# A change to a kernel

A Trainium2 kernel in Tile. Each change is traced through the code before it is run; then its result is given, and at the end why.

## The inputs

From the reference program:

~~~python
D_MODEL = 1024
BATCH = 1
SEQ = 256
DEPTH = 2
GRID_W = 64
CTX_LEN = 256
N_MIXERS = 2
N_MLA_LAYERS = (DEPTH + 1) // 2
N_GDN_LAYERS = DEPTH // 2
DEEPNORM_ALPHA = (2.0 * DEPTH) ** 0.25
DEEPNORM_BETA = (8.0 * DEPTH) ** -0.25
N_MOD = 6
LN_EPS = 1e-5
RMS_EPS = 1e-6
MLA_HEADS = D_MODEL // 128
MLA_Q_RANK = D_MODEL // 2
MLA_KV_RANK = D_MODEL // 4
MLA_NOPE = 128
MLA_ROPE = 64
MLA_V = 128
MLA_IN_W = MLA_Q_RANK + MLA_KV_RANK + MLA_ROPE
MLA_SCALE = (MLA_NOPE + MLA_ROPE) ** -0.5
Q_BLOCK = 128
ROPE_THETA = 10000.0
GDN_K_HEADS = D_MODEL // 128
GDN_V_HEADS = 2 * GDN_K_HEADS
GDN_DK = 128
GDN_DV = 128
GDN_KW = GDN_K_HEADS * GDN_DK
GDN_VW = GDN_V_HEADS * GDN_DV
GDN_QKV_W = 2 * GDN_KW + GDN_VW
GDN_IN_W = GDN_QKV_W + GDN_VW + 4 * GDN_V_HEADS
GDN_CONV = 5
CHUNK = 64
D_FF = int(math.ceil(8 * D_MODEL / 3 / 256)) * 256
kernel_name = 'hybrid_mla_gdn_dit_prefix_trunk'
_drawn_inputs = setup_inputs
def setup_inputs(seed: int = 0) -> dict:
    key = jax.random.key(seed)
    ks = jax.random.split(key, 24)
    f32 = jnp.float32
    def nrm(i, shape, std=1.0):
        return std * jax.random.normal(ks[i], shape, f32)
    D = D_MODEL
    nA, nB = N_MLA_LAYERS, N_GDN_LAYERS
    a_log = jnp.log(jax.random.uniform(ks[20], (nB, 2, GDN_V_HEADS), f32, 1.0, 16.0))
    dt = jnp.exp(jax.random.uniform(ks[21], (nB, 2, GDN_V_HEADS), f32, math.log(1e-3), math.log(1e-1)))
    dt_bias = dt + jnp.log(-jnp.expm1(-dt))
    return {
        'x': nrm(0, (BATCH, SEQ, D)),
        'c': nrm(1, (BATCH, D)),
        'ctx': nrm(2, (BATCH, CTX_LEN, D)),
        'c_ctx': nrm(3, (D,)),
        'w_mod': nrm(4, (DEPTH, D, N_MOD * D), D ** -0.5),
        'b_mod': nrm(5, (DEPTH, N_MOD * D), 0.01),
        'ln1_g': 1.0 + nrm(6, (DEPTH, D), 0.02),
        'ln1_b': nrm(7, (DEPTH, D), 0.01),
        'ln2_g': 1.0 + nrm(8, (DEPTH, D), 0.02),
        'ln2_b': nrm(9, (DEPTH, D), 0.01),
        'w_ffn_in': nrm(10, (DEPTH, D, 2 * D_FF), D ** -0.5),
        'w_ffn_out': nrm(11, (DEPTH, D_FF, D), DEEPNORM_BETA * D_FF ** -0.5),
        'mla_w_in': nrm(12, (nA, D, MLA_IN_W), D ** -0.5),
        'mla_q_norm': 1.0 + nrm(13, (nA, MLA_Q_RANK), 0.02),
        'mla_kv_norm': 1.0 + nrm(14, (nA, MLA_KV_RANK), 0.02),
        'mla_w_q_up': nrm(15, (nA, MLA_Q_RANK, MLA_HEADS * (MLA_NOPE + MLA_ROPE)), MLA_Q_RANK ** -0.5),
        'mla_w_kv_up': nrm(16, (nA, MLA_KV_RANK, MLA_HEADS * (MLA_NOPE + MLA_V)), MLA_KV_RANK ** -0.5),
        'mla_w_out': nrm(17, (nA, MLA_HEADS * MLA_V, D), DEEPNORM_BETA * (MLA_HEADS * MLA_V) ** -0.5),
        'gdn_w_in': nrm(18, (nB, D, GDN_IN_W), D ** -0.5),
        'gdn_conv': nrm(19, (nB, GDN_CONV, GDN_QKV_W), GDN_CONV ** -0.5),
        'gdn_a_log': a_log,
        'gdn_dt_bias': dt_bias,
        'gdn_norm': 1.0 + nrm(22, (nB, GDN_DV), 0.02),
        'gdn_w_out': nrm(23, (nB, GDN_VW, D), DEEPNORM_BETA * GDN_VW ** -0.5),
    }
def setup_inputs(seed=0):
    import zlib
    import numpy as np
    out = dict(_drawn_inputs(seed))
    spreads = {}
    factors = {'b_mod': 6.295,
     'ln1_b': 4.061,
     'ln2_b': 3.783,
     'mla_q_norm': 8.0,
     'mla_kv_norm': 8.0,
     'gdn_norm': 8.0}
    for name, (base, spread) in spreads.items():
        noise = np.random.default_rng([zlib.crc32(name.encode()), seed]).standard_normal(out[name].shape)
        drawn = base * np.exp(spread * noise) if base else spread * noise
        out[name] = jnp.asarray(drawn.astype(out[name].dtype))
    for name, factor in factors.items():
        out[name] = (out[name] * factor).astype(out[name].dtype)
    return out
~~~

## The kernel

This version passes the check below. Parts that the changes do not touch are left out, as marked.

~~~python
from collections import deque
from contextlib import ExitStack, nullcontext
import concourse.bass as bass
import concourse.tile as tile
from concourse import mybir
from concourse._compat import with_exitstack
F32 = mybir.dt.float32
F32R = mybir.dt.float32r
I32 = mybir.dt.int32
AF = mybir.ActivationFunctionType
ALU = mybir.AluOpType
AX = mybir.AxisListType.X
PSUM = bass.MemoryType.PSUM
P = 128
D = 1024
NB = D // P
TS = 256
T = 2 * TS
# ... lines 19 to 22 left out
RMS_EPS = 1e-6
# ... lines 24 to 32 left out
PC_BMOD = _take(96)
# ... lines 34 to 40 left out
NPAR = _off
# ... lines 42 to 50 left out
GC_CEN = _take(2 * P)
GC_AFT = _take(2 * P)
GC_MASK = _take(2 * P)
GC_CMASK = _take(64)
# ... lines 55 to 72 stand in the diff
def tile_trunk(ctx: ExitStack, tc: tile.TileContext, xT, params, consts, gconsts, wmod, w0, w1, out):
    nc = tc.nc
    V, S, G, PE = nc.vector, nc.scalar, nc.gpsimd, nc.tensor
    cp = ctx.enter_context(tc.tile_pool(name="cp", bufs=1))
    bp = ctx.enter_context(tc.tile_pool(name="bp", bufs=1))
    dr = ctx.enter_context(tc.tile_pool(name="dr", bufs=1, space=bass.MemoryType.DRAM))
    env = {}
    def open_pool(st, name, bufs=1, **kw):
        return st.enter_context(tc.tile_pool(name=name, bufs=bufs, reuse_waits="tile", **kw))
    def open_psum(st, name, **tags):
        env["ps"] = open_pool(st, name, space=PSUM)
        env["tags"] = tags
    def bank(name="bank", tag="bank"):
        tags = env["tags"]
        if tag not in tags:
            tag = "bank" if "bank" in tags else "pj"
        return env["ps"].tile([P, 512], F32, name=name, tag=tag, bufs=tags[tag])
    def after(ins):
        return nullcontext() if ins is None else tc.issue_after(ins.ins)
    par = cp.tile([P, NPAR], F32, name="par")
# ... lines 93 to 101 stand in the diff
            self.ready, self.raw, self.cur, self.pos = deque(), None, None, 4
        def fetch(self):
            i, half = divmod(self.next, 2)
            self.next += 1
            wp = env["wp"]
            if half == 0:
                self.raw = wp.tile([P, 1024], F32, name="raw", tag="raw", bufs=env["raw"])
                nc.sync.dma_start(out=self.raw, in_=self.dram[i])
            src = self.raw[:, 512 * half:512 * half + 512]
            hi = wp.tile([P, 512], F32R, name="whi", tag="whi")
            lo = wp.tile([P, 512], F32R, name="wlo", tag="wlo")
            E = G if i % env["pool_lo"] == 1 else V
            with tc.high_priority(SPLIT_FIRST):
# ... lines 115 to 123 stand in the diff
        def take(self, n=1):
            if self.pos >= 4:
                self.prefetch()
                self.cur, self.pos = self.ready.popleft(), 0
# ... lines 128 to 130 left out
    def mm3(ps_ap, a, b, first, last, **kw):
        PE.matmul(ps_ap, a[0], b[0], start=first, stop=False, **kw)
        PE.matmul(ps_ap, a[0], b[1], start=False, stop=False, **kw)
        return PE.matmul(ps_ap, a[1], b[0], start=False, stop=last, **kw)
# ... lines 135 to 143 stand in the diff
        n = len(rhs)
        for k, r in enumerate(rhs):
            for p in ps_aps:
                mm3(p, st.take(), r, k == 0, k == n - 1)
    def rsqrt8(src, f, eps, n, pool):
        t = pool.tile([P, n], F32, name="rs_t", tag=f"rs_t{n}", bufs=1)
        y = pool.tile([P, n], F32, name="rs_y", tag=f"rs_y{n}", bufs=2)
        a = src
        if f is not None:
            a = pool.tile([P, n], F32, name="rs_a", tag=f"rs_a{n}", bufs=1)
            V.tensor_scalar(a, src, f, eps, op0=ALU.mult, op1=ALU.add)
        V.tensor_scalar(y.bitcast(I32), a.bitcast(I32), -0.5, MAGIC, op0=ALU.mult, op1=ALU.add)
# ... lines 156 to 163 stand in the diff
        for i, sq in enumerate(sqs):
            for t in range(n // P):
                with after(first):
# ... lines 167 to 173 stand in the diff
            sl = slice(t * P, t * P + P)
            V.tensor_scalar(dg[:, sl], ident, y[:, t:t + 1], -float(D) / 8, op0=ALU.mult, op1=ALU.mult)
            PE.matmul(bc[:, sl], o_mean, dg[:, sl], start=True, stop=True)
        return bc[:, 0:n]
    sc = cp.tile([P, 16], F32, name="sc")
    cst = cp.tile([P, NB, 32], F32, name="cst")
# ... lines 180 to 183 left out
    S.activation(sc, craw, AF.Tanh, scale=0.5)
    V.scalar_tensor_tensor(sc, sc, 1.0, craw, op0=ALU.add, op1=ALU.mult)
    V.tensor_scalar(cst[:, :, 0:2], sc.rearrange("p (k s) -> p k s", s=2), 0.5, None, op0=ALU.mult)
    modv = [cp.tile([P, 48, 2], F32, name=f"modv{l}") for l in range(2)]
    env["mods"] = deque()
    def mod_part(l, js, i):
        pool, tag, bufs, tag2, bufs2, ptag = env["mraw"]
        e, half = divmod(i, 2)
        w = pool.tile([P, 1024], F32, name="mraw", tag=tag, bufs=bufs)
        nc.sync.dma_start(out=w, in_=wmod[l, js[e], half])
        if i == 0:
            env["mps"] = bank("modps", ptag)
        p = env["mps"]
        for b in range(4):
            PE.matmul(p[32 * b:32 * b + 32, e * TS:e * TS + TS], cst[:, 4 * half + b], w[:, b * TS:b * TS + TS],
                      start=half == 0, stop=half == 1, tile_position=(0, 32 * b))
        if i < 3:
            return
        m = pool.tile([P, 2 * TS], F32, name="modsb", tag=tag2, bufs=bufs2)
        S.activation(m, p, AF.Copy)
        for t in range(4):
            PE.matmul(p[:, 2 * t:2 * t + 2], m[:, t * P:t * P + P], fold, start=True, stop=True)
        for e, j in enumerate(js):
            o = PC_BMOD + l * 48 + 2 * j
            V.tensor_tensor(modv[l][:, 2 * j:2 * j + 2], p[:, 4 * e:4 * e + 4].rearrange("p (m s) -> p m s", m=2),
                            par[:, o:o + 2].unsqueeze(2).to_broadcast([P, 2, 2]), op=ALU.add)
# ... lines 210 to 222 stand in the diff
        o = PC_LN + l * 32 + i * 8
        return par[:, o:o + 8]
    def tok(s):
        return slice(s * TS, s * TS + TS)
# ... lines 227 to 230 left out
    def ln_mod(l, g, b, lm, c_shift, c_scale):
        s1 = cp.tile([P, 8, 2], F32, name="ln1s", tag="ln1s")
        A = cp.tile([P, 8, 2], F32, name="lnA", tag="lnA")
        B = cp.tile([P, 8, 2], F32, name="lnB", tag="lnB")
        V.tensor_scalar(s1, mod(lm, c_scale), 1.0, None, op0=ALU.add)
        V.tensor_tensor(A, s1, lnp(l, g).unsqueeze(2).to_broadcast([P, 8, 2]), op=ALU.mult)
        V.tensor_tensor(B, s1, lnp(l, b).unsqueeze(2).to_broadcast([P, 8, 2]), op=ALU.mult)
        V.tensor_tensor(B, B, mod(lm, c_shift), op=ALU.add)
        return A, B
    class Residual:
        def __init__(self, r, n, pool, base, quick=False):
# ... lines 242 to 245 left out
            sq = self.pool.tile([P, self.n], F32, name="lnsq", tag="lnsq", bufs=2)
            S.activation(sq, self.r[:, m], AF.Square)
            return sq
        def count(self, j, x, last):
            nt = self.n // P
            if self.st is None:
                self.st = bank("lnstat", env["lntags"][0])
            for t in range(nt):
                with after(self.first):
                    ins = PE.matmul(self.st[:, j * nt + t:j * nt + t + 1], x[:, t * P:t * P + P], o_mean[:, 0:1],
                                    start=self.first is None, stop=last, skip_group_check=True)
                self.first = self.first or ins
        def add(self, p, g, m, streams, first, final):
            r = self.r
            base = self.base if first else r
            for i, s in enumerate(streams):
                V.scalar_tensor_tensor(r[:, m, tok(i)], p[:, tok(i)], g[:, m, s:s + 1], base[:, m, tok(i)], op0=ALU.mult, op1=ALU.add)
            if not final:
                return
            if m == 0:
                mp = bank("lnshift", env["lntags"][1])
                PE.matmul(mp[:, :self.n], o_mean, r[:, 0], start=True, stop=True)
                S.activation(self.shift, mp[:, :self.n], AF.Copy, scale=float(NB))
                V.tensor_tensor(r[:, 0], r[:, 0], self.shift, op=ALU.subtract)
                V.tensor_tensor(base[:, 1:NB], base[:, 1:NB], self.shift.unsqueeze(1).to_broadcast([P, NB - 1, self.n]), op=ALU.subtract)
            if m == 1:
                self.E.tensor_tensor(self.sum, r[:, 0], r[:, 1], op=ALU.add)
                V.tensor_tensor(self.sqs, self.square(0), self.square(1), op=ALU.add)
            elif 1 < m < NB - 1:
# ... lines 275 to 321 stand in the diff
        return [(u[0][:, k, sl], u[1][:, k, sl]) for k in range(n)]
    def mla(st, banks, pool, hp):
        ckv = (pool.tile([P, 2, T], F32R, name="ckvh"), pool.tile([P, 2, T], F32R, name="ckvl"))
        cq2 = hp.tile([P, 8, T], F32R, name="cq", tag="r")
# ... lines 326 to 332 left out
            return pool.tile([P, 2, T], F32, name="A", tag="A", bufs=10)
# ... lines 334 to 342 left out
            def squares():
                for m in range(n):
                    sq = pool.tile([P, T], F32, name="lrsq", tag="lrsq", bufs=2)
                    S.activation(sq, raws[m // 2][:, m % 2], AF.Square)
                    yield sq
# ... lines 348 to 419 left out
                        mx = pool.tile([P, 1], F32, name="mx", tag="mx", bufs=4)
# ... lines 421 to 446 left out
    def swiglu(st, up, n, res, g, streams, pool, nparts):
        k = NFF // nparts
        for q in range(nparts):
# ... lines 450 to 463 left out
                V.tensor_tensor(sg, sg, pu, op=ALU.mult)
                split(sg, hid[0][:, f], hid[1][:, f])
            hp_ = parts(hid, k, slice(0, n))
            for m in range(NB):
# ... lines 468 to 474 stand in the diff
        upl = parts(u, NB, tok(1))
        def tl(shape, tag, bufs=1, dt=F32):
            return pool.tile(list(shape), dt, name=tag, tag=tag, bufs=bufs)
        mask = tl([P, 2, P], "mask")
# ... lines 479 to 489 left out
        XA = [tl([P, 8, 64], f"XA{i}") for i in range(2)]
        def big():
            return tl([P, 1024], "N", NBUF)
        b1, b2, b3 = big(), big(), big()
# ... lines 494 to 501 left out
        tp = bank("batp", "tp")
# ... lines 503 to 513 left out
        V.tensor_scalar(flat(beta), flat(beta), 1.0, None, op0=ALU.add)
        V.reciprocal(flat(beta), flat(beta))
        S.activation(e, yv, AF.Abs)
        S.activation(e, e, AF.Exp, scale=-1.0)
        V.tensor_scalar(s_, e, 2.0, None, op0=ALU.add)
        V.reciprocal(s_, s_)
        V.tensor_tensor(s_, s_, e, op=ALU.mult)
        V.tensor_tensor(s2, s_, s_, op=ALU.mult)
# ... lines 522 to 524 left out
        V.scalar_tensor_tensor(q_, q_, 1.0, s_, op0=ALU.add, op1=ALU.mult)
        V.tensor_scalar(q_, q_, 2.0, None, op0=ALU.mult)
        V.scalar_tensor_tensor(q_, yv, 0.0, q_, op0=ALU.max, op1=ALU.add)
# ... lines 528 to 545 left out
        tp = bank("gccT", "av")
# ... lines 547 to 552 left out
        def proj_bank(name):
            early[0] += 1
            return bank(name, ("pj", "ch", "pj", "ch", "ch")[early[0] % 5] if early[2] else "pj")
# ... lines 556 to 558 left out
        def conv(p, fb, ns, dst):
            n = ns * TS
            def v3(t):
                return t[:, 0:n].rearrange("p (s t) -> p s t", s=ns)
            pad = pads[npad[0] % 4][:, 0:ns]
            npad[0] += 1
            S.activation(pad[:, :, 2:2 + TS], p.rearrange("p (s t) -> p s t", s=ns), AF.Copy)
            at, th = tl([P, T], "acc", 2), v3(tl([P, T], "th", 2))
            acc = v3(at)
            def w(k):
                return cw[:, k, fb:fb + 1]
            S.activation(acc, pad[:, :, 0:TS], AF.Copy, scale=w(0))
            S.activation(th, pad[:, :, 4:4 + TS], AF.Copy, scale=w(4))
            G.tensor_tensor(acc, acc, th, op=ALU.add)
            for k in (1, 2, 3):
                V.scalar_tensor_tensor(acc, pad[:, :, k:k + TS], w(k), acc, op0=ALU.mult, op1=ALU.add)
            S.activation(th, acc, AF.Tanh)
            dst = th if dst is None else v3(dst)
            V.scalar_tensor_tensor(dst, th, 1.0, acc, op0=ALU.add, op1=ALU.mult)
            return dst.rearrange("p s t -> p (s t)"), at
        def squares(xs, dst):
            x, sq = xs
            n = x.shape[1]
            sq = sq[:, 0:n]
            S.activation(sq, x, AF.Square)
            p = turn_bank("ssq")
            for c in range(n // P):
                PE.matmul(p[:, c:c + 1], sq[:, c * P:c * P + P], o_one[:, 0:1], start=True, stop=True)
# ... lines 587 to 594 stand in the diff
                else:
# ... lines 596 to 620 stand in the diff
            s = groups[g]
            Dd = tl([P, 32, 32], "m")
            for b in range(4):
                nc.sync.dma_start(out=Dd[32 * b:32 * b + 32],
# ... lines 625 to 631 left out
            kk = tl([P, 8, 32], "kkc")
# ... lines 633 to 637 left out
            G.tensor_tensor(Dd, Dd, s["bh"].rearrange("p d k c e -> p (d k c e)").unsqueeze(2).to_broadcast([P, 32, 32]), op=ALU.mult)
# ... lines 639 to 661 left out
        def values(n):
# ... lines 663 to 669 left out
            for e_ in range(2):
                p = proj_bank("v")
                linear(st, p, up)
                vt_, _ = conv(p, 16 + 2 * n + e_, 2, None)
                tp = turn_bank("vt")
# ... lines 675 to 679 left out
        def decays(n):
            g, k = n // 2, n % 2
            s = groups[g]
            KT, QT, bh = s["KT"][:, k], s["QT"][:, k], s["bh"][:, :, k]
            N = []
            for d in range(2):
                n4 = big().rearrange("p (q t) -> p q t", q=8)
                nc.sync.dma_start(out=n4, in_=gdr[g, d, 8 * k:8 * k + 8].partition_broadcast(P))
                N.append(n4)
            for d in range(2):
                for i in range(0, 8, 4):
                    nv = N[d][:, i:i + 4]
# ... lines 692 to 705 stand in the diff
            for d in range(2):
                for q in range(8):
                    x = N[d][:, q]
                    V.scalar_tensor_tensor(x, kk[:, q // 2 * P:q // 2 * P + P], bh[:, d, q // 2, q % 2:q % 2 + 1], x, op0=ALU.mult, op1=ALU.mult)
            units.setdefault(n, {}).update(N=N, at=at)
        def invert(n):
            g, k = n // 2, n % 2
            yb, xb_ = tl([P, 2, 8, 32], "yb", 2), tl([P, 2, 8, 32], "xb", 2)
# ... lines 714 to 717 left out
            N, X = units[n]["N"], XA[n % 2]
            if n < 2:
                G.memset(X, 0.0)
            B = [slice(32 * b, 32 * b + 32) for b in range(4)]
            H = [slice(0, 64), slice(64, 128)]
            tb = ((0, 1, 2, 3), (3, 2, 1, 0))
            for b in range(4):
                place(X[B[b], :, B[b % 2]], xb_[B[b], b // 2])
            def qv(p, n):
                return p[:, 0:8 * n].rearrange("p (q i) -> p q i", q=8)
            p = qv(bank("T32", "inv"), 32)
            for q in range(8):
                for d in range(2):
                    for a, b in (tb[d][0:2], tb[d][2:4]):
                        PE.matmul(p[B[b], q], N[d][B[a], q, B[b]], xb_[B[a], d, q], start=True, stop=True, tile_position=(32 * a, 32 * b))
            t = tl([P, 8, 32], "t32", 2)
            S.activation(t, p, AF.Copy, scale=-1.0)
            for d in range(2):
# ... lines 736 to 751 stand in the diff
                    PE.matmul(p[H[1 - d], q], N[d][H[d], q, H[1 - d]], X[H[d], q], start=True, stop=True, tile_position=(64 * d, 64 - 64 * d))
            t = tl([P, 8, 64], "t64", 2)
            S.activation(t, p, AF.Copy, scale=-1.0)
            p = qv(bank("Y64", "inv"), 64)
# ... lines 756 to 760 left out
        def scan(n):
            g, k = n // 2, n % 2
            s, un = groups[g], units[n]
            N, at, Kt, Vt = un["N"], un["at"], un["Kt"], un["Vt"]
            KT, QT, bh, bd = s["KT"][:, k], s["QT"][:, k], s["bh"][:, :, k], s["bd"][:, :, k]
# ... lines 766 to 768 left out
            av = avb.rearrange("p (c e n) -> p c e n", c=2, e=2)
            opened = None
            order = ((0, 1, 2, 3), (1, 0, 3, 2))
            for t in range(4):
                for d in range(2):
                    c = order[d][t]
                    cs = slice(c * P, c * P + P)
                    Sk = Sm[d].rearrange("p e n -> p (e n)")
                    rr = Vt[:, c]
                    def tkn(x, e_):
                        return x[:, d, n, c, e_:e_ + 1]
# ... lines 780 to 804 stand in the diff
                        for e_ in range(2):
                            S.activation(w[:, e_], pw[:, e_ * P:e_ * P + P], AF.Copy, scale=bh[:, d, c, e_:e_ + 1])
                        for e_ in range(2):
                            with after(opened):
                                ins = PE.matmul(av[:, c - 2, e_], at[:, d, c - 2, e_], w[:, e_],
# ... lines 810 to 821 left out
        def finish(ns):
            s, k0, nu = groups[ns[0] // 2], ns[0] % 2, len(ns)
            ss = tl([P, 2, 4], "oss", 2)[:, 0:nu]
            for k, n in enumerate(ns):
                o = units[n]["o"].rearrange("p c e n -> p (c e) n")
                for a in range(4):
                    S.activation(tl([P, P], "osq"), o[:, a], AF.Square, accum_out=ss[:, k, a:a + 1])
# ... lines 829 to 835 stand in the diff
            for k, n in enumerate(ns):
                o = units[n]["o"]
                ov = o.rearrange("p c e n -> p (c e) n")
                V.tensor_tensor(ov, ov, fac[:, k].unsqueeze(2).to_broadcast([P, 4, P]), op=ALU.mult)
                zt = tl([P, 2, TS], "zt", 2)
                nc.sync.dma_start(out=zt, in_=zdr[:, 2 * n:2 * n + 2])
                tp = bank("oT", "tp" if n in (4, 5) else "ch")
                for e_ in range(2):
                    for c in range(2):
                        PE.transpose(tp[:, e_ * TS + c * P:e_ * TS + c * P + P], o[:, c, e_], ident)
                zf = zt.rearrange("p a t -> p (a t)")
                V.scalar_tensor_tensor(zf, tp, gn, zf, op0=ALU.mult, op1=ALU.mult)
                if n < 6:
# ... lines 849 to 865 stand in the diff
            for i in range(2):
                with after(ins):
                    ins = linear(st, p[:, i * TS:i * TS + TS], upl)
            th, zt = tl([P, T], "th", 2), tl([P, 2, TS], "zt", 2)
# ... lines 870 to 872 left out
        y, ob = [], []
        def output(i):
            if i == 0:
                y.extend(new_u((P, 16, TS)))
                ob.extend([bank("out", t), None] for t in ("pj", "pj", "tp", "inv"))
            for n in range(*(OUT_PARTS[i] if i < 2 else (0, 0)), 2):
                yz = tl([P, 2, TS], "zt", 2)
# ... lines 880 to 901 stand in the diff
    open_psum(pa, "ps0", lr=7, md=1)
    banks = [bank("lr", "lr") for _ in range(7)]
    with tc.tile_pool(name="xin", bufs=1, reuse_waits="tile") as xp:
        x0 = xp.tile([P, NB, T], F32, name="x0")
        mods_in(xp, 8)
        u = new_u()
        A = cp.tile([P, 8, 2], F32, name="lnA", tag="lnA")
# ... lines 909 to 935 left out
    ln = open_pool(l0, "ln0")
    h = hp.tile([P, NB, T], F32, name="h")
    nc.sync.dma_start(out=h, in_=xT)
    g = gate(0, 2)
# ... lines 940 to 961 stand in the diff
        env["wp"], env["ahead"], env["pool_lo"], env["raw"] = wp1, 4, 2, 3
        st1.prefetch()
        env.update(old)
    env["last"] = next_layer
    with tc.tile_pool(name="ffn0", bufs=1, reuse_waits="tile") as pool:
        swiglu(st0, parts(u), T, res, g, (0, 1), pool, 2)
# ... lines 968 to 977 stand in the diff
    linears(st1, head, parts(u))
# ... lines 979 to 985 stand in the diff
    h = rp.tile([P, NB, TS], F32, name="h1")
    nc.sync.dma_start(out=h, in_=hl)
# ... lines 988 to 1000 stand in the diff
    env["lntags"] = ("bank", "bank")
    g = gate(1, 5)
    res = Residual(rp.tile([P, NB, TS], F32, name="r1", tag="r1"), TS, rp, h)
# ... lines 1004 to 1013 stand in the diff
            nc.sync.dma_start(out=out[:, fb - 1:fb + 1], in_=res.r[:, fb - 1:fb + 1])
    pd.close()
    l1.close()
def _blk(w, k, m):
# ... lines 1018 to 1049 left out
    return L + _ffn_blocks(ffn_in, ffn_out, 2)
def _layer1_blocks(np, wi, w_out, ffn_in, ffn_out):
    L = []
    for k in range(8):
        L += [np.concatenate([wi[k * P:(k + 1) * P, 6144:6208], np.zeros((P, 64), np.float32)], axis=1), _blk(wi, k, 8), _blk(wi, k, 9)]
# ... lines 1055 to 1061 stand in the diff
            ms += [32 + 2 * i, 33 + 2 * i]
    for m in ms:
        L += [_blk(wi, k, m) for k in range(8)]
    for k0, k1 in OUT_PARTS:
# ... lines 1066 to 1081 left out
    inv = np.float32(10000.0) ** (-(np.float32(2.0) * np.arange(f, dtype=np.float32)) / np.float32(32.0))
# ... lines 1083 to 1099 left out
        at = slice(d * P, d * P + P)
# ... lines 1101 to 1112 left out
    par = np.zeros((P, NPAR), np.float32)
# ... lines 1114 to 1132 left out
_OUT = (P, NB, TS)
def kernel(**inputs):
# ... lines 1135 to 1142 left out
    for name, a in given.items():
        arrays[f"in_{name}_dram"] = a
        args.append(nc.dram_tensor(f"in_{name}_dram", a.shape, _mybir.dt.from_np(a.dtype), kind="ExternalInput").ap())
    args.append(nc.dram_tensor("out_0_dram", _OUT, _mybir.dt.from_np(np.dtype("float32")), kind="ExternalOutput").ap())
# ... lines 1147 to 1151 left out
~~~

## The check

Each version is built for the chip and then run in the instruction-level simulator with its race detector on. The run must end, and the outputs must be finite and agree with the reference within bounds. A version can fail by a data race, a semaphore race, a deadlock, NaN or inf, wrong values, a read of memory that it has not written, or a refusal by the build. The simulator fills memory that was never written with NaN and refuses most reads of bytes that still belong to an earlier tile. Tile gives a tile its slot at its first write; tiles of one tag take their slots in the order in which the code first writes them, while other ready work may be reordered; a deadlock over slots is found when the kernel is built.

## Change 1, to the kernel above

~~~diff
--- before.py
+++ after.py
@@ -55,18 +55,18 @@
 NGC = _off
 FFN_HEAD = 2
 GDN_STEPS = []
-for _x in """keys0 base0 values0 keys1 base1 decays0 invert0 values1 decays1 invert1 gates0 gates1 keys2 base2
-        scan0 decays2 invert2 values2 gates2 gates3 scan1 decays3 invert3 values3 keys3 base3 gates4
+for _x in """keys0 base0 queries0 values0 keys1 base1 queries1 decays0 invert0 values1 decays1 invert1 gates0 gates1 keys2 base2 queries2
+        scan0 decays2 invert2 values2 gates2 gates3 scan1 decays3 invert3 values3 keys3 base3 queries3 gates4
         scan2 finish0 decays4 invert4 values4 gates5 scan3 decays5 invert5 values5 gates6
         scan4 finish1 decays6 invert6 values6 gates7 scan5 decays7 invert7 values7 finish2 scan6 out0
         scan7 out1 last6 out2 last7""".split():
     GDN_STEPS.append((_x[:-1], int(_x[-1])))
 OUT_PARTS = ((0, 8), (8, 12), (12, 14), (14, 16))
 URGENT = dict(scan=2000, invert=1500)
-BASE_V = (0,)
+BASE_V = (0, 1)
 NBUF = 6
+LN1_MODS = 3
 SPLIT_FIRST = 150
-MODS_AT = {1: 2, 2: 2, 3: 2, 4: 2}
 def f32(ap):
     return ap.bitcast(F32)
 @with_exitstack
@@ -93,9 +93,10 @@
     nc.scalar.dma_start(out=par, in_=params)
     ident = cp.tile([P, P], F32, name="ident")
     nc.scalar.dma_start(out=ident, in_=consts[:, CC_ID:CC_ID + P])
-    o_mean, o_one, o_eighth = (cp.tile([P, P], F32, name=n) for n in ("o_mean", "o_one", "o_eighth"))
-    for t, v in ((o_mean, 1.0 / D), (o_one, 1.0), (o_eighth, -0.125)):
+    o_mean, o_one, i_eighth = (cp.tile([P, P], F32, name=n) for n in ("o_mean", "o_one", "i_eighth"))
+    for t, v in ((o_mean, 1.0 / D), (o_one, 1.0)):
         G.memset(t, v)
+    V.tensor_scalar(i_eighth, ident, -0.125, None, op0=ALU.mult)
     class Stream:
         def __init__(self, dram):
             self.dram, self.n, self.next = dram, 2 * dram.shape[0], 0
@@ -115,9 +116,11 @@
                 S.activation(hi, src, AF.Copy)
                 E.tensor_tensor(lo, src, f32(hi), op=ALU.subtract)
             self.ready.append((hi, lo))
-            for _ in range(env["mods_each"]):
+            a, b = env["mods_rate"]
+            for _ in range(a if self.next % b == 0 else 0):
                 if env["mods"]:
-                    mod_part(*env["mods"].popleft())
+                    f, *x = env["mods"].popleft()
+                    f(*x)
         def prefetch(self):
             while len(self.ready) < env["ahead"] and self.next < self.n:
                 self.fetch()
@@ -135,9 +138,11 @@
     def split(src, hi, lo):
         S.activation(hi, src, AF.Copy)
         V.tensor_tensor(lo, src, f32(hi), op=ALU.subtract)
-    def linear(st, ps_ap, rhs):
+    def linear(st, ps_ap, rhs, midway=None):
         n = len(rhs)
         for k, r in enumerate(rhs):
+            if k == n // 2 and midway:
+                midway()
             ins = mm3(ps_ap, st.take(), r, k == 0, k == n - 1)
         return ins
     def linears(st, ps_aps, rhs):
@@ -156,8 +161,8 @@
         for c in (1.0, 0.25, 0.0625):
             V.tensor_tensor(t, y, y, op=ALU.mult)
             V.scalar_tensor_tensor(t, t, c, a, op0=ALU.mult, op1=ALU.mult)
-            V.scalar_tensor_tensor(y, t, -3.0, y, op0=ALU.add, op1=ALU.mult)
-        return a, y
+            ins = V.scalar_tensor_tensor(y, t, -3.0, y, op0=ALU.add, op1=ALU.mult)
+        return a, y, ins
     def rms_rows(sqs, nblk, n, eps, pool, tag="bank"):
         v = bank("ssum", tag)
         first = None
@@ -167,7 +172,7 @@
                     ins = PE.matmul(v[:, t:t + 1], sq[:, t * P:t * P + P], o_mean[:, 0:1],
                                     start=first is None, stop=(i == nblk - 1), skip_group_check=True)
                 first = first or ins
-        _, y = rsqrt8(v[:, 0:n // P], float(D) / (nblk * P), eps, n // P, pool)
+        _, y, _ = rsqrt8(v[:, 0:n // P], float(D) / (nblk * P), eps, n // P, pool)
         dg = pool.tile([P, n], F32, name="rs_d", tag="rs_d", bufs=1)
         bc = bank("rstd", tag)
         for t in range(n // P):
@@ -210,13 +215,41 @@
     def mod_pair(l, *js):
         for i in range(4):
             mod_part(l, js, i)
+    def mod_sums(l, q, i):
+        pool = env["msum"]
+        w = pool.tile([P, 4, TS], F32, name="mraw", tag="mraw", bufs=2)
+        nc.sync.dma_start(out=w.rearrange("p b n -> p (b n)"), in_=wmod[l, 2 * q + i // 2, i % 2])
+        if i == 0:
+            env["macc"] = pool.tile([P, 2, 2, TS], F32, name="macc", tag="macc", bufs=1)
+        acc = env["macc"]
+        for b in range(4):
+            for s in range(2):
+                x, f = acc[:, s, i // 2], cst[:, 4 * (i % 2) + b, s:s + 1]
+                if b + i % 2 == 0:
+                    V.tensor_scalar(x, w[:, b], f, None, op0=ALU.mult)
+                else:
+                    V.scalar_tensor_tensor(x, w[:, b], f, x, op0=ALU.mult, op1=ALU.add)
+        if i < 3:
+            return
+        p = bank("modps", "md")
+        for b in range(4):
+            PE.matmul(p[32 * b:32 * b + 32, 0:TS], o_one[:, 0:32], acc[:, b // 2, b % 2], start=True, stop=True, tile_position=(0, 32 * b))
+        m = pool.tile([P, 2 * TS], F32, name="modsb", tag="modsb", bufs=1)[:, 0:TS]
+        S.activation(m, p[:, 0:TS], AF.Copy)
+        for t in range(2):
+            PE.matmul(p[:, 4 * t:4 * t + 4], m[:, t * P:t * P + P], ident[:, 0:P:32], start=True, stop=True)
+        o = PC_BMOD + l * 48 + 4 * q
+        V.tensor_tensor(modv[l][:, 4 * q:4 * q + 4].rearrange("p (h t) s -> p h t s", h=2),
+                        p[:, 0:8].rearrange("p (t s h) -> p h t s", t=2, s=2),
+                        par[:, o:o + 4].rearrange("p (h t) -> p h t", h=2).unsqueeze(3).to_broadcast([P, 2, 2, 2]), op=ALU.add)
     def pairs(l, q0, q1):
-        return [(l, (2 * q, 2 * q + 1), i) for q in range(q0, q1) for i in range(4)]
-    def mods_in(pool, bufs):
-        env["mraw"] = (pool, "mraw", bufs, "modsb", 1, "md")
+        return [(mod_part, l, (2 * q, 2 * q + 1), i) for q in range(q0, q1) for i in range(4)]
+    def mods_in(pool, bufs, bufs2=1, tag="md"):
+        env["mraw"] = (pool, "mraw", bufs, "modsb", bufs2, tag)
     def flush_mods():
         while env["mods"]:
-            mod_part(*env["mods"].popleft())
+            f, *x = env["mods"].popleft()
+            f(*x)
     def mod(l, c):
         return modv[l][:, 8 * c:8 * c + 8]
     def lnp(l, i):
@@ -275,47 +308,43 @@
                 self.E.tensor_tensor(self.sum, self.sum, r[:, m], op=ALU.add)
                 V.tensor_tensor(self.sqs, self.sqs, self.square(m), op=ALU.add)
             elif m == NB - 1:
-                self.count(0, self.sum, False)
-                self.count(1, self.sqs, False)
                 self.count(0, r[:, m], True)
                 self.count(1, self.square(m), True)
+        def count_sums(self):
+            self.count(0, self.sum, False)
+            self.count(1, self.sqs, False)
         def normalize(self):
             n, nt, pool, st = self.n, self.n // P, self.pool, self.st
             mv, var = (pool.tile([P, nt], F32, name=x, tag=x, bufs=1) for x in ("lnmean", "lnvar"))
-            S.activation(mv, st[:, 0:nt], AF.Copy)
+            V.tensor_copy(mv, st[:, 0:nt])
             V.tensor_tensor(var, mv, mv, op=ALU.mult)
             V.tensor_tensor(var, st[:, nt:2 * nt], var, op=ALU.subtract)
             V.tensor_scalar(var, var, 0.0, LN_EPS, op0=ALU.max, op1=ALU.add)
-            out = []
-            def spread(x, ones, E):
-                dg = pool.tile([P, nt, P], F32, name="lndiag", tag="lnsq", bufs=2)
-                E.tensor_tensor(dg, ident.unsqueeze(1).to_broadcast([P, nt, P]), x.unsqueeze(2).to_broadcast([P, nt, P]), op=ALU.mult)
+            def spread(x, diag):
                 bc = bank("lnbc", env["lntags"][1])
                 for t in range(nt):
-                    PE.matmul(bc[:, t * P:t * P + P], ones, dg[:, t], start=True, stop=True)
+                    PE.matmul(bc[:, t * P:t * P + P], x[:, t:t + 1].to_broadcast([P, P]), diag, start=True, stop=True)
                 return bc[:, 0:n]
-            mb = spread(mv, o_one, G)
-            _, y = rsqrt8(var, None, 0.0, nt, pool)
-            return mb, spread(y, o_eighth, V)
-    def make_u(r, mb, rs, A, B, u, streams, pool):
-        done = [None, None]
+            mb = spread(mv, ident)
+            _, y, ins = rsqrt8(var, None, 0.0, nt, pool)
+            return mb, spread(y, i_eighth), ins
+    def make_uh(r, mb, rs, ins, A, B, u, streams, pool, l, g, b, hh, sl):
+        done = [ins, ins]
+        f = pool.tile([P, rs.shape[1]], F32, name="rstd", tag="lnshift", bufs=1)
+        S.activation(f, rs, AF.Copy)
         for fb in range(NB):
             with after(done[-2]):
                 V.tensor_tensor(r[:, fb], r[:, fb], mb, op=ALU.subtract)
             for i, s in enumerate(streams):
-                sl = tok(i)
-                a, b = A[:, fb, s:s + 1], B[:, fb, s:s + 1]
+                ts, x, y = tok(i), A[:, fb, s:s + 1], B[:, fb, s:s + 1]
                 w = pool.tile([P, TS], F32, name="uw", tag="uw", bufs=2)
-                ins = V.scalar_tensor_tensor(w, r[:, fb, sl], a, rs[:, sl], op0=ALU.mult, op1=ALU.mult)
-                S.activation(u[0][:, fb, sl], w, AF.Identity, bias=b)
-                V.scalar_tensor_tensor(u[1][:, fb, sl], w, b, f32(u[0][:, fb, sl]), op0=ALU.add, op1=ALU.subtract)
+                ins = V.scalar_tensor_tensor(w, r[:, fb, ts], x, rs[:, ts] if fb == 0 else f[:, ts], op0=ALU.mult, op1=ALU.mult)
+                S.activation(u[0][:, fb, ts], w, AF.Identity, bias=y)
+                V.scalar_tensor_tensor(u[1][:, fb, ts], w, y, f32(u[0][:, fb, ts]), op0=ALU.add, op1=ALU.subtract)
             done.append(ins)
-    def make_h(l, g, b, r, rs, hh, sl, pool):
-        f = pool.tile([P, rs.shape[1]], F32, name="rstd", tag="lnshift", bufs=1)
-        S.activation(f, rs, AF.Copy)
         for fb in range(NB):
             G.tensor_tensor(hh[:, fb], r[:, fb, sl], f[:, sl], op=ALU.mult)
-            G.tensor_scalar(hh[:, fb], hh[:, fb], lnp(l, g)[:, fb:fb + 1], lnp(l, b)[:, fb:fb + 1], op0=ALU.mult, op1=ALU.add)
+            S.activation(hh[:, fb], hh[:, fb], AF.Identity, scale=lnp(l, g)[:, fb:fb + 1], bias=lnp(l, b)[:, fb:fb + 1])
     def new_u(shape=(P, NB, T)):
         return (bp.tile(list(shape), F32R, name="uhi", tag="uhi"), bp.tile(list(shape), F32R, name="ulo", tag="ulo"))
     def parts(u, n=NB, sl=slice(0, T)):
@@ -468,7 +497,7 @@
                 if q == nparts - 1 and m == NB - 2:
                     env["last"]()
                 p = bank("ffo")
-                linear(st, p[:, :n], hp_)
+                linear(st, p[:, :n], hp_, res.count_sums if q == nparts - 1 and m == NB - 1 else None)
                 res.add(p, g, m, streams, q == 0, q == nparts - 1)
     def gdn(st, u, head, pool):
         up = parts(u)
@@ -587,8 +616,8 @@
             V.tensor_scalar(dst, p[:, 0:n // P], RMS_EPS, None, op0=ALU.add)
         groups = {}
         def keys(g):
-            KT, QT = tl([P, 2, T], "KT", 3), tl([P, 2, TS], "QT", 3)
-            ss = tl([P, 12], "ss", 2)
+            KT = tl([P, 2, T], "KT", 3)
+            ss = tl([P, 8], "ss", 2)
             for k in range(2):
                 if g == 0:
                     p = head[1 + k]
@@ -596,25 +625,31 @@
                     p = proj_bank("k")
                     linear(st, p, up)
                 squares(conv(p, 8 + 2 * g + k, 2, KT[:, k]), ss[:, 4 * k:4 * k + 4])
-            for k in range(2):
-                p = proj_bank("q")
-                linear(st, p[:, :TS], upl)
-                squares(conv(p[:, :TS], 2 * g + k, 1, QT[:, k]), ss[:, 8 + 2 * k:10 + 2 * k])
-            ka, r8 = rsqrt8(ss, None, 0.0, 12, pool)
-            irk, rk2 = tl([P, 2, 4], "irk", 3), tl([P, 8], "rk2", 2)
-            V.scalar_tensor_tensor(irk.rearrange("p k c -> p (k c)"), r8[:, 0:8], -0.125, ka[:, 0:8], op0=ALU.mult, op1=ALU.mult)
-            V.reciprocal(rk2, ka[:, 0:8])
-            rq, rq2 = tl([P, 2, 2], "rq", 3), tl([P, 2, 2], "rq2", 3)
-            q8 = r8[:, 8:12]
-            V.tensor_scalar(rq.rearrange("p k c -> p (k c)"), q8, 128 ** -0.5 / 64, None, op0=ALU.mult)
-            V.scalar_tensor_tensor(rq2.rearrange("p k c -> p (k c)"), q8, 1.0 / (64 * 128 * 128), q8, op0=ALU.mult, op1=ALU.mult)
+            rk2 = tl([P, 8], "rk2", 2)
+            V.reciprocal(rk2, ss)
             bh, bd = tl([P, 2, 2, 4, 2], "bh", 3), tl([P, 2, 2, 4, 2], "bd", 3)
             gu = slice(2 * g, 2 * g + 2)
             def kc(t):
                 return t.rearrange("p d k c e -> p d (k c) e")
             V.tensor_tensor(kc(bh), kc(beta[:, :, gu]), rk2.unsqueeze(1).unsqueeze(3).to_broadcast([P, 2, 8, 2]), op=ALU.mult)
             V.tensor_tensor(kc(bd), kc(bh), kc(edec[:, :, gu]), op=ALU.mult)
-            groups[g] = dict(KT=KT, QT=QT, irk=irk, rq=rq, rq2=rq2, bh=bh, bd=bd)
+            groups[g] = dict(KT=KT, ss=ss, bh=bh, bd=bd)
+        def queries(g):
+            QT = tl([P, 2, TS], "QT", 3)
+            ss = tl([P, 12], "ssq", 2)
+            for k in range(2):
+                p = proj_bank("q")
+                linear(st, p[:, :TS], upl)
+                squares(conv(p[:, :TS], 2 * g + k, 1, QT[:, k]), ss[:, 8 + 2 * k:10 + 2 * k])
+            V.tensor_copy(ss[:, 0:8], groups[g]["ss"])
+            ka, r8, _ = rsqrt8(ss, None, 0.0, 12, pool)
+            irk = tl([P, 2, 4], "irk", 3)
+            V.scalar_tensor_tensor(irk.rearrange("p k c -> p (k c)"), r8[:, 0:8], -0.125, ka[:, 0:8], op0=ALU.mult, op1=ALU.mult)
+            rq, rq2 = tl([P, 2, 2], "rq", 3), tl([P, 2, 2], "rq2", 3)
+            q8 = r8[:, 8:12]
+            V.tensor_scalar(rq.rearrange("p k c -> p (k c)"), q8, 128 ** -0.5 / 64, None, op0=ALU.mult)
+            V.scalar_tensor_tensor(rq2.rearrange("p k c -> p (k c)"), q8, 1.0 / (64 * 128 * 128), q8, op0=ALU.mult, op1=ALU.mult)
+            groups[g].update(QT=QT, irk=irk, rq=rq, rq2=rq2)
         def place(dst, src):
             G.tensor_scalar(dst, src, 1.0, 0.0, op0=ALU.mult, op1=ALU.add)
         def base(g, E):
@@ -692,14 +727,14 @@
                     G.tensor_tensor(nv, nv, mask[:, d].unsqueeze(1).to_broadcast([P, 4, P]), op=ALU.add)
                     for q in range(i, i + 4):
                         S.activation(N[d][:, q], N[d][:, q], AF.Exp, bias=ngc[:, d, n, q // 2, q % 2:q % 2 + 1])
-            qk = bank("qk", "pj")
+            qk = bank("qk", "inv")
             for c in range(2):
                 PE.matmul(qk[:, c * P:c * P + P], KT[:, TS + c * P:TS + c * P + P], QT[:, c * P:c * P + P], start=True, stop=True)
             at = tl([P, 2, 2, 2, P], "at", 2)
             for d in range(2):
                 V.tensor_tensor(at[:, d], qk[:, 0:TS].rearrange("p (c t) -> p c t", c=2).unsqueeze(2).to_broadcast([P, 2, 2, P]),
                                 N[d][:, 4:8].rearrange("p (c e) t -> p c e t", c=2), op=ALU.mult)
-            kk = bank("kk", "pj")
+            kk = bank("kk", "inv")
             for c in range(4):
                 x = KT[:, c * P:c * P + P]
                 PE.matmul(kk[:, c * P:c * P + P], x, x, start=True, stop=True)
@@ -736,16 +771,18 @@
                 for b in range(4):
                     place(N[d][B[b], :, B[b]], yb[B[b], d])
             pb = bank("Y32", "inv")
+            ps = [qv(pb[:, TS * d:TS * d + TS], 32) for d in range(2)]
             for d in range(2):
-                p = qv(pb[:, TS * d:TS * d + TS], 32)
                 a0, b0, a1, b1 = tb[d]
                 for q in range(8):
-                    PE.matmul(p[B[b0], q], yb[B[b0], d, q], t[B[b0], q], start=True, stop=True, tile_position=(32 * b0, 32 * b0))
-                    PE.matmul(p[B[a0], q], t[B[b0], q], yb[B[b0], d, q], start=True, stop=True, tile_position=(32 * b0, 32 * a0))
-                    PE.matmul(p[B[a1], q], t[B[b1], q], yb[B[b1], d, q], start=True, stop=True, tile_position=(32 * b1, 32 * a1))
-                S.activation(X[B[b0], :, B[a0 % 2]], p[B[b0]], AF.Copy)
-                V.tensor_copy(N[d][B[a0], :, B[b0]], p[B[a0]])
-                V.tensor_copy(N[d][B[a1], :, B[b1]], p[B[a1]])
+                    PE.matmul(ps[d][B[b0], q], yb[B[b0], d, q], t[B[b0], q], start=True, stop=True, tile_position=(32 * b0, 32 * b0))
+                    PE.matmul(ps[d][B[a0], q], t[B[b0], q], yb[B[b0], d, q], start=True, stop=True, tile_position=(32 * b0, 32 * a0))
+                    PE.matmul(ps[d][B[a1], q], t[B[b1], q], yb[B[b1], d, q], start=True, stop=True, tile_position=(32 * b1, 32 * a1))
+            for d in range(2):
+                a0, b0, a1, b1 = tb[d]
+                S.activation(X[B[b0], :, B[a0 % 2]], ps[d][B[b0]], AF.Copy)
+                V.tensor_copy(N[d][B[a0], :, B[b0]], ps[d][B[a0]])
+                V.tensor_copy(N[d][B[a1], :, B[b1]], ps[d][B[a1]])
             p = qv(bank("T64", "inv"), 64)
             for q in range(8):
                 for d in range(2):
@@ -780,25 +817,26 @@
                     if t > 0:
                         ks = bank("ks", "ch")
                         PE.matmul(ks[:, :TS], KT[:, cs], Sk, start=True, stop=True)
-                        if c >= 2:
-                            PE.matmul(ks[:, TS:], QT[:, (c - 2) * P:(c - 2) * P + P], Sk, start=True, stop=True)
                         rr = tl([P, 2, P], "rr", 3)
                         for e_ in range(2):
                             V.scalar_tensor_tensor(rr[:, e_], ks[:, e_ * P:e_ * P + P], tkn(neg, e_), Vt[:, c, e_], op0=ALU.mult, op1=ALU.add)
                     pw = bank("pw", "ch")
                     for e_ in range(2):
                         PE.matmul(pw[:, e_ * P:e_ * P + P], N[d][:, 2 * c + e_], rr[:, e_], start=True, stop=True)
+                    if c >= 2:
+                        PE.matmul(ks[:, TS:], QT[:, (c - 2) * P:(c - 2) * P + P], Sk, start=True, stop=True)
                     if t < 3:
+                        kd = pw[:, TS:] if t == 0 else ks[:, :TS]
                         wd = tl([P, 2, P], "wd", 3)
                         for e_ in range(2):
                             S.activation(wd[:, e_], pw[:, e_ * P:e_ * P + P], AF.Copy, scale=bd[:, d, c, e_:e_ + 1])
-                        PE.matmul(pw[:, TS:], Kt[:, c], wd.rearrange("p e n -> p (e n)"), start=True, stop=True)
+                        PE.matmul(kd, Kt[:, c], wd.rearrange("p e n -> p (e n)"), start=True, stop=True)
                         if t == 0:
-                            S.activation(Sk, pw[:, TS:], AF.Copy)
+                            S.activation(Sk, kd, AF.Copy)
                         else:
                             for e_ in range(2):
                                 V.scalar_tensor_tensor(Sm[d][:, e_], Sm[d][:, e_], tkn(egl, e_),
-                                                       pw[:, TS + e_ * P:TS + e_ * P + P], op0=ALU.mult, op1=ALU.add)
+                                                       kd[:, e_ * P:e_ * P + P], op0=ALU.mult, op1=ALU.add)
                     if c >= 2:
                         w = tl([P, 2, P], "w", 2)
                         first = t == 2
@@ -829,7 +867,7 @@
             ks = slice(k0, k0 + nu)
             sv = ss.rearrange("p k (c e) -> p (k c) e", e=2)
             V.tensor_tensor(sv, sv, s["rq2"][:, ks].rearrange("p k c -> p (k c)").unsqueeze(2).to_broadcast([P, 2 * nu, 2]), op=ALU.mult)
-            _, y8 = rsqrt8(ss.rearrange("p k a -> p (k a)"), 1.0, RMS_EPS, 4 * nu, pool)
+            _, y8, _ = rsqrt8(ss.rearrange("p k a -> p (k a)"), 1.0, RMS_EPS, 4 * nu, pool)
             fac = tl([P, 2, 4], "fac", 2)[:, 0:nu]
             V.tensor_tensor(fac.rearrange("p k (c e) -> p (k c) e", e=2), y8.rearrange("p (a e) -> p a e", e=2),
                             s["rq"][:, ks].rearrange("p k c -> p (k c)").unsqueeze(2).to_broadcast([P, 2 * nu, 2]), op=ALU.mult)
@@ -849,17 +887,20 @@
                     nc.sync.dma_start(out=ydr[:, 2 * n:2 * n + 2], in_=zt)
                 else:
                     split(zt, y[0][:, 2 * n:2 * n + 2], y[1][:, 2 * n:2 * n + 2])
-        def project(k0, k1, out_block=None):
+        def project(k0, k1, out_block=None, midway=None):
             for m in range(NB):
                 b, ins = ob[m // 2]
                 for k in range(k0, k1):
+                    if midway and m == NB - 1 and k == k1 - 1:
+                        midway()
                     sl = b[:, m % 2 * TS:m % 2 * TS + TS]
                     with after(ins):
                         first = mm3(sl, st.take(), (y[0][:, k], y[1][:, k]), ins is None, k == 15, skip_group_check=True)
                     if ins is None:
                         ins = ob[m // 2][1] = first
-                if k1 == 16:
-                    out_block(m, ob[m // 2][0][:, m % 2 * TS:m % 2 * TS + TS])
+                if k1 == 16 and m % 2:
+                    for i in (m - 1, m):
+                        out_block(i, b[:, i % 2 * TS:i % 2 * TS + TS])
         def gates(n):
             p = proj_bank("z")
             ins = None
@@ -880,22 +921,17 @@
                 nc.sync.dma_start(out=yz, in_=ydr[:, n:n + 2])
                 split(yz, y[0][:, n:n + 2], y[1][:, n:n + 2])
             project(*OUT_PARTS[i])
-        work = dict(keys=keys, base=lambda g: base(g, V if g in BASE_V else G), values=values, decays=decays, invert=invert, scan=scan,
+        work = dict(keys=keys, queries=queries, base=lambda g: base(g, V if g in BASE_V else G), values=values, decays=decays, invert=invert, scan=scan,
                     gates=gates, out=output, finish=lambda g: finish([2 * g, 2 * g + 1]), last=lambda n: finish([n]))
-        env["mraw"] = (pool, "N", NBUF, "acc", 2, "inv")
-        mods = deque(range(4, 12))
-        for n_, (step, i) in enumerate(GDN_STEPS):
-            for _ in range(MODS_AT.get(n_, 0)):
-                q = 2 * mods.popleft()
-                mod_pair(1, q, q + 1)
+        for step, i in GDN_STEPS:
             early[2] &= step != "scan"
             with tc.high_priority(URGENT[step]) if step in URGENT else nullcontext():
                 work[step](i)
-        return lambda out_block: project(*OUT_PARTS[3], out_block)
+        return lambda *x: project(*OUT_PARTS[3], *x)
     st0, st1 = Stream(w0), Stream(w1)
     l0, l1 = ExitStack(), ExitStack()
-    env["wp"] = open_pool(l0, "wp0", 6)
-    env["ahead"], env["pool_lo"], env["raw"], env["mods_each"] = 6, 4, 4, 2
+    env["wp"] = open_pool(l0, "wp0", 5)
+    env["ahead"], env["pool_lo"], env["raw"], env["mods_rate"] = 5, 4, 4, (2, 1)
     env["lntags"] = ("bank", "bank")
     rp = open_pool(l0, "rp0")
     pa = ExitStack()
@@ -940,22 +976,22 @@
     res = Residual(rp.tile([P, NB, T], F32, name="r", tag="r"), T, ln, h)
     op = parts(o)
     mx = ExitStack()
-    mods_in(open_pool(mx, "mx"), 8)
+    mods_in(open_pool(mx, "mx"), 10)
     for m in range(NB):
         p = bank("mo")
-        linear(st0, p, op)
+        linear(st0, p, op, res.count_sums if m == NB - 1 else None)
         res.add(p, g, m, (0, 1), True, True)
     A, B = ln_mod(0, 0, 1, 0, 3, 4)
     u = new_u()
-    mb, rs = res.normalize()
-    for x in pairs(1, 0, 4):
-        mod_part(*x)
+    mb, rs, ins = res.normalize()
+    env["mods"].extend(pairs(1, 0, LN1_MODS))
+    flush_mods()
     mx.close()
-    make_u(res.r, mb, rs, A, B, u, (0, 1), ln)
-    make_h(0, 0, 1, res.r, rs, h, slice(0, T), ln)
+    make_uh(res.r, mb, rs, ins, A, B, u, (0, 1), ln, 0, 0, 1, h, slice(0, T))
     g = gate(0, 5)
     res = Residual(rp.tile([P, NB, T], F32, name="r", tag="r"), T, ln, h)
-    mods_in(env["wp"], 2)
+    env["msum"], env["mods_rate"] = env["wp"], (1, 2)
+    env["mods"].extend((mod_sums, 1, q, i) for q in range(LN1_MODS, 12) for i in range(4))
     wp1 = open_pool(l1, "wp1", 4, side="right")
     def next_layer():
         old = dict(env)
@@ -968,10 +1004,9 @@
     flush_mods()
     A, B = ln_mod(0, 2, 3, 1, 0, 1)
     u = new_u()
-    mb, rs = res.normalize()
-    make_u(res.r, mb, rs, A, B, u, (0, 1), ln)
+    mb, rs, ins = res.normalize()
     hl = dr.tile([P, NB, TS], F32, name="hl_dram")
-    make_h(0, 2, 3, res.r, rs, h[:, :, 0:TS], tok(1), ln)
+    make_uh(res.r, mb, rs, ins, A, B, u, (0, 1), ln, 0, 2, 3, h[:, :, 0:TS], tok(1))
     nc.sync.dma_start(out=hl, in_=h[:, :, 0:TS])
     env["wp"], env["ahead"], env["pool_lo"], env["raw"] = wp1, 4, 2, 3
     head = [bank("head") for _ in range(3)]
@@ -979,7 +1014,7 @@
     pb_.close()
     l0.close()
     pc = ExitStack()
-    open_psum(pc, "psC", pj=2, tp=1, inv=1, ch=3, av=1)
+    open_psum(pc, "psC", pj=2, tp=1, inv=2, ch=2, av=1)
     with tc.tile_pool(name="gdn", bufs=1, reuse_waits="tile") as pool:
         last = gdn(st1, u, head, pool)
     rp = open_pool(l1, "rp1")
@@ -988,13 +1023,12 @@
     g = gate(1, 2)
     res = Residual(rp.tile([P, NB, TS], F32, name="r1", tag="r1"), TS, rp, h, True)
     env["lntags"] = ("av", "ch")
-    last(lambda m, p: res.add(p, g, m, (1,), True, True))
+    last(lambda m, p: res.add(p, g, m, (1,), True, True), res.count_sums)
     env["wp"], env["ahead"], env["pool_lo"], env["raw"] = open_pool(l1, "wp2", 6), 6, 8, 4
     A, B = ln_mod(1, 0, 1, 1, 3, 4)
     u = new_u()
-    mb, rs = res.normalize()
-    make_u(res.r, mb, rs, A, B, u, (1,), rp)
-    make_h(1, 0, 1, res.r, rs, h, tok(0), rp)
+    mb, rs, ins = res.normalize()
+    make_uh(res.r, mb, rs, ins, A, B, u, (1,), rp, 1, 0, 1, h, tok(0))
     pc.close()
     pd = ExitStack()
     open_psum(pd, "psD", bank=8)
@@ -1004,10 +1038,16 @@
     env["last"] = lambda: None
     with tc.tile_pool(name="ffn1", bufs=1, reuse_waits="tile") as pool:
         swiglu(st1, parts(u, NB, tok(0)), TS, res, g, (1,), pool, 1)
-    mb, rs = res.normalize()
+    mb, rs, ins = res.normalize()
+    ms = rp.tile([P, TS], F32, name="mean")
+    S.activation(ms, mb, AF.Copy)
+    for fb in range(4, NB):
+        G.tensor_tensor(res.r[:, fb], res.r[:, fb], ms, op=ALU.subtract)
     for fb in range(NB):
         o = res.r[:, fb]
-        V.tensor_tensor(o, o, mb, op=ALU.subtract)
+        if fb < 4:
+            with after(ins):
+                V.tensor_tensor(o, o, mb, op=ALU.subtract)
         V.scalar_tensor_tensor(o, o, lnp(1, 2)[:, fb:fb + 1], rs, op0=ALU.mult, op1=ALU.mult)
         S.activation(o, o, AF.Identity, bias=lnp(1, 3)[:, fb:fb + 1])
         if fb % 2:
@@ -1055,7 +1095,9 @@
     ms = []
     for step, i in GDN_STEPS:
         if step == "keys":
-            ms += ([8 + 2 * i, 9 + 2 * i] if i else []) + [2 * i, 2 * i + 1]
+            ms += [8 + 2 * i, 9 + 2 * i] if i else []
+        elif step == "queries":
+            ms += [2 * i, 2 * i + 1]
         elif step == "values":
             ms += [16 + 2 * i, 17 + 2 * i]
         elif step == "gates":
~~~

### Trace

1. Hunks in order.
 - Constants: `queriesN` steps added, `BASE_V` widened, `LN1_MODS = 3`, `MODS_AT` removed.
 - `o_eighth` becomes `i_eighth`, a scaled identity.
 - `fetch` pops `(f, *x)` tuples at `mods_rate`.
 - `linear` gains `midway`; `rsqrt8` returns its last instruction.
 - New `mod_sums`: tags `mraw`, `macc`, `modsb` and a `md` bank.
 - `Residual`: the counting of `sum` and `sqs` moves into `count_sums`; `spread` uses a broadcast stationary operand; `make_u` and `make_h` merge.
 - `swiglu` passes `count_sums` as midway.
 - `keys` splits into `keys` and `queries`.
 - `qk` and `kk` move to `inv`; `invert` reorders the Y32 copies; `scan` puts `kd` in `ks` or `pw`.
 - `project` gains `midway` and calls `out_block` in pairs.
 - Driver: `wp0` has 5 slots, psC has inv=2, ch=2, and `last` gets `res.count_sums`. The tail subtracts the mean partly on GpSimd. Layer-1 block order follows `queries`.

2. `spread`: is the broadcast the right way round? The stationary operand is `x[:, t:t+1].to_broadcast([P, P])`, whose value at (k, m) is x[k]. The moving operand is the identity, so out[m, n] = x[n]. With `i_eighth` it is -x[n]/8. The old form gave the same from ones and diag(x). Both operands are SBUF F32, and `ident` is loaded before `i_eighth` reads it.

3. `mod_sums`: part i=0 has b=0, so `b + i % 2 == 0` initialises `acc[:, s, 0]`. Parts b=1..3 accumulate with `cst[:, b]`, then i=1 with b=0..3 with `cst[:, 4 + b]`. Part i=2 initialises `acc[:, s, 1]`. All eight k blocks are covered for each half.
 Matmul b reads `acc[:, b // 2, b % 2]` into its own quadrant, so rows 32b hold s=b//2, h=b%2. The second matmul with `ident[:, 0:P:32]` puts them in column 4t+2s+h, which `"p (t s h) -> p h t s"` undoes. Destination 4q+2h+t equals 2j+t for j=2q+h, as in `mod_part`. The layout agrees.

4. Does `next_layer`, with `env.update(old)`, restore a stale `macc`? The queue holds (12-3)*4 = 36 parts, one per two fetches, so 72 fetches drain it. D_FF is 2816, so 22 blocks; up weights are 22*2*8 = 352 blocks, 88 fetches, and they are spread over two halves with 44 down fetches. Total 132. `env["last"]()` comes at the last part's m = 6, near the end, after the queue is empty. No restored accumulator is used. `ln_mod(0, 2, 3, 1, 0, 1)` needs q 0..3, and `flush_mods()` stands before it.

5. `wp0` with 5 slots and `ahead` 5: `take` at pos 4 has four ready pairs, fetches a fifth into the slot of the finished pair, then pops. The count fits.

6. `count_sums` in `swiglu` and the `mo` loop: the midway call runs inside `linear` for m = 7, at k = 11//2 = 5 or 8//2 = 4. By then `res.add(...)` for m = 6 has been traced, since each iteration ends with its own add. `self.sum` therefore holds blocks 0..6, and `count(0, r[:, m], True)` adds block 7. The first count matmul has `start=True`; the others are issued after it without start, and the Trainium skill (PSUM) says such writes overwrite where the bit was cleared and add where it is set. These two call sites are complete.

7. `queries`: `QT`, `irk`, `rq`, `rq2` are now filled later. Unit n reads group n // 2, and `values0` follows `queries0`, `decays2` follows `queries1`, `decays4` follows `queries2` and `decays6` follows `queries3`, so printed reads find their entries. `ss[:, 0:8]` is copied and 8:12 is written by the two `squares` calls, so all 12 columns of `ssq` are written. The stream order emits `[2 * i, 2 * i + 1]` at `queries`, matching the takes. Part of `base` is left out, so whether it reads `irk` cannot be read off.

8. `scan`: is `ks` undefined at t=0? `order` gives c = 0 and 1 there; c >= 2 only at t = 2, 3, so `ks` exists. `kd = ks[:, :TS]` overwrites columns already read into `rr`, and those reads are tracked. Its start clears bits but not data, so `ks[:, TS:]` keeps the query product. Banks total 2+1+2+2+1 = 8. At t=1 one `ks` and one `pw` are live, fitting two `ch` slots; the lines after the `av` matmul are left out.

9. `invert`: both directions write disjoint column halves of `Y32` before the copies read it. In `decays`, `qk` and `kk` are read before `invert` needs further `inv` slots. `ob` takes one `inv` at `out0`, after `invert7`.

10. `project(14, 16, out_block, midway)`: when is block 6 added? For even m the condition `if k1 == 16 and m % 2:` is false. Trips: m=1 calls `out_block` for 0 and 1; m=3 for 2 and 3; m=5 for 4 and 5. At m=6 nothing is called. At m=7, k=14 does an mm3; at k=15 `if midway and m == NB - 1 and k == k1 - 1:` calls `res.count_sums`. The loop `for i in (m - 1, m)` then calls `out_block(6)` and `out_block(7)`.

11. What does `count_sums` see there? `self.sum` and `self.sqs` have been extended by add(1)..add(5), so they hold blocks 0..5. The matmuls are traced before `add(6)`, and Tile orders the later update of `self.sum` after their read. `add(6)` takes `elif 1 < m < NB - 1:` and adds block 6 to sums that no later line counts. `add(7)` counts only `r[:, 7]` and its square. Could another call recover block 6? The `m == NB - 1` branch no longer counts `self.sum`, and `normalize` reads `st` directly. Nothing does.

12. Size of the effect: the layer-1 mixer's layer norm divides seven blocks' sums by D = 1024. `r` was shifted by block 0's mean, so E[x^2] loses about one eighth and `rsqrt8` returns about 1/sqrt(0.875), 7 percent too large. The mean also misses block 6's share, per token. `make_uh` carries both into `u` and `h`. The final layer norm removes a common scale from `h`, but the fixed biases `lnp(1, 1)` and modulation do not scale with it, and the swiglu product grows nonlinearly. A residual error of percent order remains, far above the error of the three-product splitting in `mm3`. All values stay finite, because the variance is clamped and `LN_EPS` added.

13. `make_uh` and the tail: `f` is an SBUF copy, so the GpSimd multiply reads no PSUM, which the Trainium skill (PSUM) forbids. `ms` is likewise an SBUF copy of `mb` before GpSimd subtracts it for fb 4..7, while Vector handles 0..3. No block is subtracted twice.

14. Weighing: one certain fault, on every schedule, is that `count_sums` in `project` runs before `out_block(6)`, dropping block 6 from the layer-1 statistics. Unseen lines leave some doubt about slots and space, and the check's bound is not printed. The forecast is a run that ends with finite but wrong outputs.

Verdict before the run: it gives wrong values (chance of passing: 6 in 100).

### Result

The version failed with a data race.

~~~text
PsumBankConflict: PSUM bank conflict (core 0): PE WRITE(Y32_7200) and the earlier PE WRITE(Y32_7200) both use PSUM bank 1, partitions 64-95, and nothing orders them: the earlier instruction is PE instruction #3856 and engine PE is only synchronized with PE instructions through #3829. PSUM collision: two Tensor Engine matmuls from different row tiles (stationary operands at SBUF partitions 96 and 64, tiling mode 32x32) write the same PSUM bank quadrant (partitions 64-95 and 64-95) without ordering. The PE array runs different row tiles of one tiling mode concurrently; on trn2 this is NRT error 1004 (PSUM_COLLISION) at 4 or more fp32 columns per matmul and silently wrong sums at 1-2 columns.
Prior Instruction I-7224 :  PE Matmult out=[dt.float32@Y32_7200_set+32992:[[512, 32], [1, 32]]] in=[dt.float32@yb_7146_set+49376:[[512, 32], [1, 32]], dt.float32@t32_7190_set+24800:[[256, 32], [1, 32]]] start_tensor_calc=True stop_tensor_calc=True tile_size=(32, 32) tile_position=(96, 64) 
Current Instruction I-7225 :  PE Matmult wait:S[DVE_49]>=1242 out=[dt.float32@Y32_7200_set+33024:[[512, 32], [1, 32]]] in=[dt.float32@t32_7190_set+16384:[[256, 32], [1, 32]], dt.float32@yb_7146_set+33024:[[512, 32], [1, 32]]] start_tensor_calc=True stop_tensor_calc=True tile_size=(32, 32) tile_position=(64, 64) 
~~~

## Trying a fix

The message sets two writes of `Y32_7200` at partitions 64-95 against each other. Prior I-7224 is tile (96, 64): d=0, q=7, with b1=3 and a1=2. Current I-7225 is tile (64, 64): d=1, q=0, with b0=2. Both directions share `pb`. The old loop put d=0's copies between them, so d=1 waited for those reads. The change moved every copy behind both matmul loops, and queue order does not separate row tiles. A repair must give each direction its own bank; inv=2 has two, and the grouped matmuls stay. Within one direction no quadrant takes two row tiles, and no other printed site has the slip. The race also hid the fault of steps 10 and 11: `midway()` runs before `out_block(6)`. It belongs between the last two `out_block` calls.

~~~diff
--- before.py
+++ after.py
@@ -771,6 +771,5 @@
                 for b in range(4):
                     place(N[d][B[b], :, B[b]], yb[B[b], d])
-            pb = bank("Y32", "inv")
-            ps = [qv(pb[:, TS * d:TS * d + TS], 32) for d in range(2)]
+            ps = [qv(bank("Y32", "inv"), 32) for d in range(2)]
             for d in range(2):
                 a0, b0, a1, b1 = tb[d]
@@ -892,6 +891,4 @@
                 b, ins = ob[m // 2]
                 for k in range(k0, k1):
-                    if midway and m == NB - 1 and k == k1 - 1:
-                        midway()
                     sl = b[:, m % 2 * TS:m % 2 * TS + TS]
                     with after(ins):
@@ -901,4 +898,6 @@
                 if k1 == 16 and m % 2:
                     for i in (m - 1, m):
+                        if midway and i == NB - 1:
+                            midway()
                         out_block(i, b[:, i % 2 * TS:i % 2 * TS + TS])
         def gates(n):
~~~

Row tiles 96 and 64 now write different banks. The second `Y32` tile takes the slot of `T32`, whose only reader, the copy into `t`, precedes it; `T64` then waits for the copies of the first. PSUM stays at 8 banks. The sums counted before block 7 now hold blocks 0 to 6. The risks are an `inv` tile held long in left-out lines, and another fault later in the run that the race hid. A pass is more likely than not. Chance of passing: 79 in 100.

The patched version passed the check.

The run confirms that the patched build ends with no race reported and with outputs in bounds; it was not run on a chip. Separate banks cure the collision and keep the grouped matmuls. They are not the only repair, as "must" in the try has it: the copies of direction 0 put back before the matmuls of direction 1 would also order the writes, but would take back the grouping. Moving `midway()` mends the block 6 omission by the code, but no run tested that hunk alone. It gives up counting the sums before the last `mm3` of block 7, and `Y32` now takes two `inv` tiles per inversion.

## Why change 1 failed

The rule that decides the case is the Trainium skill's (PSUM): matmuls from different row tiles must not write one bank quadrant at the same time, whichever columns they write. Before the change the copies of direction 0 protected these lines, because Tile orders TensorE against ScalarE and VectorE in one bank. On trn2 error 1004 was measured at four or more fp32 columns per matmul; these matmuls write 32, so a chip can be expected to report it (not run).

The second fault, in `project`, has its own rule: a sum may be counted only after its last addend has been added, and `add(6)` is the last to extend `self.sum` and `self.sqs`.

The trace in hindsight. Step 9 went wrong: "both directions write disjoint column halves of `Y32` before the copies read it." The sentence is literally true, but it took disjoint columns as safety and never evaluated the `tile_position` values. Tabulating them gives (32,32), (32,0), (96,64) for direction 0 and (64,64), (64,96), (0,32) for direction 1. So quadrant 32-63 was exposed as well as the reported 64-95: row tiles 32 and 0 both write it. The forecast of step 14, "a run that ends with finite but wrong outputs", named the wrong kind of failure.

Steps 10 and 11 stand by the code. That fault was not reported, and the size of its effect, which step 12 estimates, was not tested by any run: the patched version mends it together with the race.

Step 6 omitted one case: layer 1 runs `swiglu` with `nparts` 1, so its midway falls at 22//2 = 11; the call is still sound.

To carry over. When a change moves PSUM copies out from between groups of tiled matmuls, list each matmul's row tile and output quadrant. Two row tiles of one tiling mode writing one bank quadrant need something other than queue order between them, even at disjoint columns.
